# A change to a kernel

A Trainium2 kernel in raw Bass. Each change is traced through the code before it is run; then its result is given, and at the end why.

## The inputs

From the reference program:

~~~python
D_MODEL = 1024
BATCH = 1
SEQ = 256
DEPTH = 2
HEAD_DIM = 64
SB_HEADS = 4
NSA_HEADS = 8
NSA_GROUPS = 2
NSA_HPG = NSA_HEADS // NSA_GROUPS
NSA_BRANCHES = 3
MLA_HEADS = 4
MLA_NOPE = 64
MLA_ROPE = 32
MLA_V = 64
MLA_QK = MLA_NOPE + MLA_ROPE
MLA_Q_LORA = 256
MLA_KV_LORA = 128
ROPE_THETA = 10000.0
Q_BLOCK = 128
CMP_LEN = 32
CMP_STRIDE = 16
CMP_HIDDEN = 256
SEL_BLOCK = 64
SEL_TOPK = 16
N_LOCAL_BLOCKS = 2
WINDOW = 512
NUM_BUCKETS = 32
MAX_DISTANCE = 1024
N_MIXERS = 3
D_FF = 2816
N_EXPERTS = 8
TOP_K = 2
EXPERT_FF = 3584
N_DENSE_LAYERS = (DEPTH + 1) // 2
N_MOE_LAYERS = DEPTH // 2
EPS = 1e-6
NEG_INF = -1e30
FORCE = 1e30
SB_W = SB_HEADS * HEAD_DIM
NSA_QW = NSA_HEADS * HEAD_DIM
NSA_KVW = NSA_GROUPS * HEAD_DIM
IN_SPLITS = (SB_W, SB_W, SB_W,
             NSA_QW, NSA_KVW, NSA_KVW, NSA_KVW, NSA_KVW, NSA_KVW, NSA_KVW, NSA_HEADS * NSA_BRANCHES,
             MLA_Q_LORA, MLA_KV_LORA, MLA_ROPE,
             N_MIXERS * D_MODEL)
IN_COLS = sum(IN_SPLITS)
~~~

The reference program's inputs, by name, type and shape:

~~~text
x: float32 [1, 256, 1024]
rel_bias_table: float32 [32, 8]
mix_norm: float32 [2, 1024]
w_in: float32 [2, 1024, 5560]
b_gate: float32 [2, 3072]
sb_w_o: float32 [2, 256, 1024]
nsa_q_norm: float32 [2, 64]
nsa_k_norm: float32 [2, 3, 64]
nsa_cmp_pos: float32 [2, 2, 32, 64]
nsa_cmp_w1: float32 [2, 2, 2048, 256]
nsa_cmp_w2: float32 [2, 2, 256, 64]
nsa_w_o: float32 [2, 512, 1024]
mla_q_a_norm: float32 [2, 256]
mla_kv_a_norm: float32 [2, 128]
mla_w_uq: float32 [2, 256, 384]
mla_w_ukv: float32 [2, 128, 512]
mla_q_norm: float32 [2, 96]
mla_k_norm: float32 [2, 96]
mla_w_o: float32 [2, 256, 1024]
w_out: float32 [2, 1024, 1024]
ffn_norm: float32 [2, 1024]
dense_w_gate: float32 [1, 1024, 2816]
dense_w_up: float32 [1, 1024, 2816]
dense_w_down: float32 [1, 2816, 1024]
moe_router: float32 [1, 1024, 8]
moe_w_gate: float32 [1, 8, 1024, 3584]
moe_w_up: float32 [1, 8, 1024, 3584]
moe_w_down: float32 [1, 8, 3584, 1024]
~~~

## The kernel

This version passes the check below. Parts that the changes do not touch are left out, as marked.

~~~python
from contextlib import ExitStack
import concourse.bass as bass
from concourse import mybir
ALU = mybir.AluOpType
ACT = mybir.ActivationFunctionType
F32 = mybir.dt.float32
F32R = mybir.dt.float32r
U32 = mybir.dt.uint32
I32 = mybir.dt.int32
AX = mybir.AxisListType
P = 128
SEQ, D = 256, 1024
NT = SEQ // P
KD = D // P
DEPTH = 2
HD = 64
EPS = 1e-6
NEG = -1e30
SBQ, SBK, SBV = 0, 256, 512
NQ, KC, VC, KS, VS, KW, VW, NG = 768, 1280, 1408, 1536, 1664, 1792, 1920, 2048
CQ, CKV, KR, GATES = 2072, 2328, 2456, 2488
# ... lines 22 to 27 stand in the diff
FF_DENSE, FF_EXPERT, N_EXPERTS = 2816, 3584, 8
EXPERT_UNITS = FF_EXPERT // 512
DENSE_GROUPS = [(f, min(512, FF_DENSE - f)) for f in range(0, FF_DENSE, 512)]
SLOT = 4096
RING = 4
MOE_RING = 6
JOBS = ([("mla", i, hp) for i in range(NT) for hp in range(2)]
        + [(kind, i, r) for i in range(NT) for r in range(4) for kind in ("sel", "win")])
FIRST_SPARSE = {i: JOBS.index(("sel", i, 0)) for i in range(NT)}
# ... lines 37 to 82 stand in the diff
        seq += [("gate", u), ("down", u - 1), ("up", u)]
    return seq + [("down", units - 1)]
DENSE_CHUNKS = ffn_chunks(len(DENSE_GROUPS))
# ... lines 86 to 91 left out
SPLIT_BUFS = 3
PASSES_OF_RING = PAIR * len(EXPERT_CHUNKS) // MOE_RING
assert PASSES_OF_RING * MOE_RING == PAIR * len(EXPERT_CHUNKS) and DENSE_HALVES % SPLIT_BUFS == 0 and EXPERT_HALVES % SPLIT_BUFS == 0
# ... lines 95 to 106 stand in the diff
        def sem(name):
            return ctx.enter_context(nc.semaphore(name))
        ps = ctx.enter_context(nc.psum_tensor("ps", [P, 8, 512], F32))
        PROJ0 = RING * SLOT
# ... lines 111 to 114 left out
        PROBST0 = MT0 + 2048
        PCT0 = PROBST0 + 1024
        arena_at = -(-nc.sbuf_base // 32) * 32
        arena = sb("arena", [P, PCT0 + 1024])
        proj = arena[:, PROJ0:BIAS0].rearrange("p (t n) -> p t n", t=NT)
        bias = arena[:, BIAS0:TMP0].rearrange("p (h k) -> p h k", h=8)
        tmp = arena[:, TMP0:CMP0]
# ... lines 122 to 125 left out
        pcT = arena[:, PCT0:].rearrange("p (h q) -> p h q", h=8)
        def rounded(name, shape, at):
            return nc.alloc_sbuf_tensor_at(name, shape, F32R, offset=arena_at + 4 * at)
        w_hi = [rounded(f"w_hi{b}", [P, SLOT // 2], PROJ0 + b * (SLOT // 2)) for b in range(2)]
        w_lo = [rounded(f"w_lo{b}", [P, SLOT // 2], PROJ0 + SLOT + b * (SLOT // 2)) for b in range(2)]
        h_hi = rounded("h_hi", [P, KD, SEQ], PROJ0 + 2 * SLOT)
        h_lo = rounded("h_lo", [P, KD, SEQ], MT0)
# ... lines 133 to 142 left out
        hT = sb("hT", [P, KD, SEQ])
# ... lines 144 to 146 left out
        mqk = heads[:, 0:NT * 8 * MQ].rearrange("p (t h d) -> p t h d", t=NT, h=8)
        mv = heads[:, NT * 8 * MQ:].rearrange("p (t h d) -> p t h d", t=NT, h=4)
        probs = mqk[:, :, :, :].rearrange("p t h d -> p (t h d)").rearrange("p (b n) -> p b n", b=3)
        pcs = cmp_x[:, 0, 0:2, :].rearrange("p g (h n) -> p g h n", h=8)
        yT_at = -(-nc.sbuf_base // 32) * 32
# ... lines 152 to 157 stand in the diff
        stick_mask = sb("stick_mask", [P, 384])
        causal = sb("causal", [P, SEQ])
# ... lines 160 to 166 stand in the diff
        trig = sb("trig", [P, 2, NT, 16])
        bgate = sb("bgate", [12, 512])
        router = sb("router", [P, KD, N_EXPERTS])
        table = sb("table", [64, 8])
# ... lines 171 to 189 left out
        NS = 2 * N_EXPERTS + 1
        xTf = xT[:, :, :].rearrange("p a b -> p (a b)")
        slots, comb = (xTf[:, o:o + NT * NS].rearrange("p (t e) -> p t e", t=NT) for o in (0, 64))
# ... lines 193 to 208 left out
        stick_tmp = tmp.rearrange("p (h k) -> p h k", h=4)
        rvec = tmp[0:8, 0:512]
        onehot = tmp[0:33, 512:1024]
        bias_dram = nc.dram_tensor("bias_by_distance", (8, 512), F32, kind="Internal").ap()
# ... lines 213 to 218 stand in the diff
        bias_out, bias_in = sem("bias_out"), sem("bias_in")
        v_done, a_done, g_done = sem("vector_done"), sem("scalar_done"), sem("gpsimd_done")
        setup_pe, setup_dve = sem("setup_pe"), sem("setup_dve")
        sq_ready, sums_ready, rstd_ready, xn_ready = sem("sq_ready"), sem("sums_ready"), sem("rstd_ready"), sem("xn_ready")
        head_sq, head_sums, head_rstd, heads_normed = sem("head_sq"), sem("head_sums"), sem("head_rstd"), sem("heads_normed")
        cmp_x_ready = sem("cmp_x_ready")
        mla_in, mla_rope_in, mla_sq, mla_sums, mla_rstd, mla_ready = (
            sem("mla_in"), sem("mla_rope_in"), sem("mla_sq"), sem("mla_sums"), sem("mla_rstd"), sem("mla_ready"))
        ng_exp = sem("ng_exp")
        stick_out = sem("stick_out")
        keys_split = sem("keys_split")
        ch_ready, ch_exp, ch_act = sem("ch_ready"), sem("ch_exp"), sem("ch_act")
        ck_sums, ck_rstd, ck_ready = sem("ck_sums"), sem("ck_rstd"), sem("ck_ready")
        stick_z, stick_ln, stick_sp, stick_t, stick_w = (
            sem("stick_z"), sem("stick_ln"), sem("stick_sp"), sem("stick_t"), sem("stick_w"))
        cmp_s, cmp_e, cmp_p = sem("cmp_s"), sem("cmp_e"), sem("cmp_p")
# ... lines 235 to 240 stand in the diff
        act_turned, a_hi_ready, a_lo_ready = sem("act_turned"), sem("a_hi_ready"), sem("a_lo_ready")
        x_dense = sem("x_dense")
        route_pe, route_dve, route_exp, routed = sem("route_pe"), sem("route_dve"), sem("route_exp"), sem("routed")
        now_ready, pick_ready = sem("now_ready"), sem("pick_ready")
        gathered, gains_applied, e_hi_ready, e_lo_ready = sem("gathered"), sem("gains_applied"), sem("e_hi_ready"), sem("e_lo_ready")
        put_turned, putT_ready = sem("put_turned"), sem("putT_ready")
        ye_ready, ye_copied, spread, added = sem("ye_ready"), sem("ye_copied"), sem("spread"), sem("added")
        x_final, out_done = sem("x_final"), sem("out_done")
        def bank(key):
            return uses[key][0]
        def bank_taken_over(pe, key):
            b, n = uses[key]
            if n > 0:
                pe.wait_ge(bank_free[b], n)
        def bank_written(eng, key):
            b, n = uses[key]
            eng.wait_ge(bank_full[b], n + 1)
        def bank_read(eng, key):
            b, n = uses[key]
            eng.wait_ge(bank_free[b], n + 1)
        def slot_of(key):
# ... lines 262 to 278 stand in the diff
            return arena[:, s * SLOT:s * SLOT + k * w].rearrange("p (k w) -> p k w", k=k)
        block = ctx.enter_context(nc.Block())
        @block.sync
        def _(sp):
            def rows(ap):
# ... lines 284 to 290 stand in the diff
                elif kind == "wo":
                    bank_written(sp, (L, "y", NT - 1, 1, 2))
                elif kind == "wout":
                    bank_written(sp, (L, "out", NT - 1, 1))
                else:
                    sp.wait_ge(lo_ready, 2 * DENSE_CHUNKS.index((kind, key[2])) + 2)
            sp.dma_start(x[:, :, :], a["x"][0].rearrange("(t p) d -> p t d", p=P)).then_inc(x_in, 16)
# ... lines 298 to 307 stand in the diff
                    parts = [(slot_view(s, KD, w), rows(a["w_in"][L, :, c0:c0 + w]))]
                elif kind == "small":
                    v = slot_view(s, 1, 1536)[:, 0, :]
                    parts = [(v[:, 0:768].rearrange("p (k w) -> p k w", k=2), rows(a["mla_w_uq"][L])),
# ... lines 312 to 330 left out
                for dst, src in parts:
                    sp.dma_start(dst, src).then_inc(full, 16)
            def expert_loads(pair, first_expert, first=False):
                for o in range(PAIR):
                    for m, (kind, u) in enumerate(EXPERT_CHUNKS):
                        n = o * len(EXPERT_CHUNKS) + m
                        if not first or n >= MOE_RING:
                            sp.wait_ge(lo_ready, pair * (PAIR * EXPERT_HALVES) + (DENSE_HALVES + 2 * (n - MOE_RING + 1)))
# ... lines 339 to 346 left out
                        if kind == "down":
                            src = a["moe_w_down"][0, one, 512 * u:512 * u + 512, :]
                        else:
                            src = a["moe_w_" + kind][0, one, :, 512 * u:512 * u + 512]
                        sp.dma_start(expert_slot(n, *chunk_shape(kind, 512)),
                                     src.rearrange("e (k p) n -> p (e k) n", p=P)).then_inc(slot_full[slot_order[n % MOE_RING]], 16)
# ... lines 353 to 355 left out
            sp.wait_ge(routed, 2)
# ... lines 357 to 360 left out
            sp.wait_ge(x_final, 1)
            sp.dma_start(out[0].rearrange("(t p) d -> p t d", p=P), x[:, :, :]).then_inc(out_done, 16)
            sp.wait_ge(out_done, 16)
        @block.gpsimd
        def _(pool):
            g = [0]
            def link(ins):
                g[0] += 1
                ins.then_inc(g_done, 1)
                pool.wait_ge(g_done, g[0])
            link(nc.gpsimd.memset(gain_rows, 0.0))
            link(nc.gpsimd.memset(table[32:64, :], NEG))
# ... lines 373 to 380 stand in the diff
                                         base=0, pattern=[[-1, P]], channel_multiplier=1))
            link(nc.gpsimd.memset(stick_mask[:, :], 0.0))
            for c in (0, 256):
                link(nc.gpsimd.affine_select(out=stick_mask[:, c:c + P], in_=stick_mask[:, c:c + P],
                                             compare_op=ALU.is_ge, fill=NEG, base=-1, pattern=[[1, P]],
# ... lines 386 to 398 left out
            def inverse_norm(s, n, done):
                link(nc.gpsimd.tensor_scalar(s, s, 1.0 / n, EPS, ALU.mult, ALU.add))
                w = s.shape[-1]
                nc.gpsimd.tensor_tensor(s, s, mhalf[0:s.shape[0], 0:w], ALU.pow).then_inc(done, 1)
# ... lines 403 to 426 left out
        def _(act_e):
            c = [0]
            def link(ins):
                c[0] += 1
                ins.then_inc(a_done, 1)
                act_e.wait_ge(a_done, c[0])
            act = nc.scalar.activation
# ... lines 434 to 457 stand in the diff
                        act_e.wait_ge(x_in, 16)
                    elif N % 2:
                        bank_read(act_e, (N // 2, "out", t, 0))
                        bank_read(act_e, (N // 2, "out", t, 1))
                    else:
# ... lines 463 to 473 stand in the diff
                read_out(key, proj[:, t, c0:c0 + w], ps[:, bank(key), 0:w])
# ... lines 475 to 489 stand in the diff
                for t in range(NT):
                    key = (L, "xt", t, 0)
                    read_out(key, xT[:, 0:4, P * t:P * t + P], ps[:, bank(key), :].rearrange("p (j q) -> p j q", j=4))
                projection_out(L, 6, 0)
                for t in range(NT):
# ... lines 495 to 499 left out
                    nc.scalar.copy(mqk[:, t, 4:8, 0:HD], both[:, :, 0:HD]).then_inc(mla_in, 1)
                    nc.scalar.copy(mv[:, t, :, :], both[:, :, HD:P]).then_inc(bank_free[bank(key)], 1)
                for t in range(NT):
                    act_e.wait_ge(mla_in, NT * L + t + 1)
                    bank_read(act_e, (L, "uq", t))
                    act_e.wait_ge(mla_rope_in, L + 1)
                    act_e.wait_ge(*((head_sums, NT * L + NT) if t == 0 else (mla_sums, NT * L + 1)))
                    act(tmp[:, 0:768], mqk[:, t, :, :].rearrange("p h d -> p (h d)"), ACT.Square).then_inc(mla_sq, 1)
# ... lines 508 to 518 left out
                act(tmp, tmp, ACT.Ln, bias=1.0).then_inc(stick_ln, 1)
# ... lines 520 to 529 left out
                for hp in range(2):
                    key = (L, "sbo", hp)
                    act_e.wait_ge(stick_out, 2 * L + hp + 1)
                    nc.scalar.copy(yT[:, hp, :], ps[:, bank(key), 0:SEQ]).then_inc(bank_free[bank(key)], 1)
# ... lines 534 to 582 left out
            def ffn_rounded_parts(chunks, q0, n0, tiles, widths, landed, slot, gate_bank, turn_bank, extra=None):
# ... lines 584 to 590 left out
                for m, (kind, u) in enumerate(chunks):
                    rows, cols = chunk_shape(kind, widths[u])
                    src = slot(m, rows, cols).rearrange("p k w -> p (k w)")
# ... lines 594 to 623 left out
            def put_out(it):
                act_e.wait_ge(put_turned, it + 1)
                nc.scalar.copy(putT, ps[:, 1, 0:SEQ]).then_inc(putT_ready, 1)
            def gathered_rounded(it):
                for h in range(2):
                    act_e.wait_ge(gains_applied, it * 2 + (h + 1))
                    nc.scalar.copy(e_hi[:, 4 * h:4 * h + 4, :], gathered_f[h].rearrange("p (j s) -> p j s", j=4)).then_inc(e_hi_ready, 1)
            gathered_rounded(0)
            act_e.sem_inc(ye_ready, 1)
            def expert(pair, o):
# ... lines 634 to 643 left out
                nc.scalar.copy(ye[:, 0:512], ps[:, 4, :]).then_inc(ye_ready, 1)
# ... lines 645 to 654 left out
        def _(dve):
            c = [0]
            V = nc.vector
            def link(ins):
                c[0] += 1
                ins.then_inc(v_done, 1)
                dve.wait_ge(v_done, c[0])
# ... lines 662 to 668 left out
            def residual_norm(L, which, col):
                N = 2 * L + (which == "norm2")
                for t in range(NT):
# ... lines 672 to 678 stand in the diff
            def projection_out(L, c_, t):
                c0, w = CHUNKS[c_]
# ... lines 681 to 691 stand in the diff
                V.tensor_reduce(sums[:, t, 0:18], tmp[:, 0:1152].rearrange("p (h d) -> p h d", d=HD), AX.X, ALU.add)
                V.tensor_reduce(sums[:, t, 18:19], tmp[:, 1152:1408], AX.X, ALU.add)
                V.tensor_reduce(sums[:, t, 19:20], tmp[:, 1408:1536], AX.X, ALU.add).then_inc(head_sums, 1)
                dve.wait_ge(head_rstd, NT * L + t + 1)
                q = proj[:, t, NQ:NQ + 512].rearrange("p (g r d) -> p g r d", g=2, r=4)
                pairs = xn[:, t, 0:512].rearrange("p (r g d) -> p g r d", r=4, g=2)
                for g in range(2):
                    V.tensor_tensor(pairs[:, g], q[:, g], bc(sums[:, t, 4 * g:4 * g + 4], HD), ALU.mult)
                for c0, n, s0 in ((KS, 2, 12), (KW, 2, 16)):
                    v = proj[:, t, c0:c0 + n * HD].rearrange("p (h d) -> p h d", d=HD)
                    V.tensor_tensor(v, v, bc(sums[:, t, s0:s0 + n], HD), ALU.mult)
                V.tensor_scalar(proj[:, t, CQ:CQ + 256], proj[:, t, CQ:CQ + 256], sums[:, t, 18:19], None, ALU.mult)
                V.tensor_scalar(proj[:, t, CKV:CKV + P], proj[:, t, CKV:CKV + P], sums[:, t, 19:20], None,
                                ALU.mult).then_inc(heads_normed, 1)
            def turned_mixer_inputs(L, t):
# ... lines 707 to 710 left out
                V.tensor_scalar(xT[:, 4:8, q], ps[:, bank(key), :].rearrange("p (j q) -> p j q", j=4),
                                gains[:, g0 + G_Q:g0 + G_Q + 1], None, ALU.mult).then_inc(bank_free[bank(key)], 1)
# ... lines 713 to 715 left out
                for kv in range(2):
                    for g in range(2):
                        for par in range(2):
                            src = b[64 * g:64 * g + 64, (2 + kv) * P:(3 + kv) * P].rearrange("p (m j) -> p m j", j=2)
# ... lines 720 to 725 left out
            def latent_heads(L, t):
# ... lines 727 to 743 left out
                link(V.tensor_tensor(r[:, 3], x1, sin, ALU.mult))
                V.tensor_tensor(x1, r[:, 0], r[:, 1], ALU.subtract)
                V.tensor_tensor(x2, r[:, 2], r[:, 3], ALU.add).then_inc(mla_ready, 1)
# ... lines 747 to 760 stand in the diff
                link(V.reciprocal(flat, flat))
                projection_out(L, 5, 1)
# ... lines 763 to 768 stand in the diff
                    bank_read(dve, (L, "uq", t))
                    bank_read(dve, (L, "ukv", t))
# ... lines 771 to 794 left out
                V.tensor_copy(ckv_c[0:N_CMP, :, :], ps[0:N_CMP, bank(key), 0:4 * HD].rearrange("p (f d) -> p f d", f=4)).then_inc(bank_free[bank(key)], 1)
# ... lines 796 to 811 left out
                for h in range(4):
                    key = (L, "S", h)
                    bank_written(dve, key)
                    V.tensor_tensor(stick[:, h, :], stick[:, h, :], ps[:, bank(key), 0:384],
                                    ALU.subtract).then_inc(bank_free[bank(key)], 1)
# ... lines 817 to 819 left out
                if L == 0:
                    for h in range(8):
                        key = (0, "flip", h)
                        bank_written(dve, key)
                        V.tensor_copy(bias[:, h, :], ps[:, bank(key), 0:384]).then_inc(bank_free[bank(key)], 1)
# ... lines 825 to 853 left out
                for t in range(NT):
                    dve.wait_ge(gates_ready, NT * L + t + 1)
                    for h in range(2):
                        to = xn[:, t, 512 * h:512 * h + 512]
                        for m in range(3):
                            key = (L, "y", t, h, m)
                            gate = proj[:, t, GATES + D * m + 512 * h:GATES + D * m + 512 * h + 512]
# ... lines 861 to 917 left out
            def ffn_remainders(chunks, q0, n0, tiles, widths, slot, up_bank, turn_bank, extra=None):
# ... lines 919 to 933 left out
                for m, (kind, u) in enumerate(chunks):
                    rows, cols = chunk_shape(kind, widths[u])
                    src = slot(m, rows, cols).rearrange("p k w -> p (k w)")
# ... lines 937 to 1005 left out
            def pick_tokens(it, first=False):
# ... lines 1007 to 1010 left out
                V.tensor_copy(now[:, 2:4], comb[:, :, bass.ds(it, 1)].rearrange("p t o -> p (t o)")).then_inc(now_ready, 1)
# ... lines 1012 to 1017 left out
            def gathered_out(it):
# ... lines 1019 to 1023 left out
                for h in range(2):
                    dve.wait_ge(e_hi_ready, it * 2 + (h + 1))
                    V.tensor_tensor(e_lo[:, 4 * h:4 * h + 4, :], gathered_f[h].rearrange("p (j s) -> p j s", j=4),
                                    e_hi[:, 4 * h:4 * h + 4, :].bitcast(F32), ALU.subtract).then_inc(e_lo_ready, 1)
# ... lines 1028 to 1058 left out
        @block.tensor
        def _(pe):
            mm, turn = nc.tensor.matmul, nc.tensor.transpose
# ... lines 1062 to 1071 stand in the diff
                    ins = turn(ps[:, bank(key), P * j:P * j + P], xn[:, t, P * (4 * h + j):P * (4 * h + j + 1)], ident[:, :])
                done(ins, key)
            def turned_norm(L, which):
# ... lines 1075 to 1078 left out
                        turn_residual((L, which, t, h), t, h)
            def project(L, c, t):
                c0, w = CHUNKS[c]
# ... lines 1082 to 1099 stand in the diff
                pairs = [xn[:, t, P * r:P * r + P] for r in range(4)]
                sources = [[p[:, c0:c0 + P] for c0 in (SBQ, SBQ + P, SBK, SBK + P)], pairs,
                           [p[:, c0:c0 + P] for c0 in (KS, KW, KC, VC)],
# ... lines 1103 to 1109 left out
            def latent_up(L, t):
                small = slot_view(slot_of((L, "small")), 1, 1536)[:, 0, :]
# ... lines 1112 to 1122 left out
            def compress_hidden(L):
# ... lines 1124 to 1127 left out
                for kv in range(2):
                    weights_landed(pe, (L, "w1", kv))
                    w1 = slot_view(slot_of((L, "w1", kv)), 16, 256)
# ... lines 1131 to 1142 left out
            def compress_out(L):
                key = (L, "c2")
                small = slot_view(slot_of((L, "small")), 1, 1536)[:, 0, :]
# ... lines 1146 to 1155 left out
            def job_scores(L, j):
# ... lines 1157 to 1160 left out
                for h in range(2):
# ... lines 1162 to 1164 left out
                    else:
                        row = (8 if kind == "sel" else 9) + 2 * h
# ... lines 1167 to 1186 left out
            def job_value(L, j):
# ... lines 1188 to 1196 left out
                for h in range(2):
# ... lines 1198 to 1206 left out
                                 stop=(kind == "mla" and kc == i))
                    if kind == "win":
                        ins = mm(o, ckv_c[0:N_CMP, 2 + h, :], pcT[0:N_CMP, 4 * h + r, :], start=False, stop=True)
# ... lines 1210 to 1222 stand in the diff
                for t in range(NT):
                    bank_read(pe, (L, "xt", t, 0))
                for h in range(4):
# ... lines 1226 to 1250 left out
                for h in range(4):
# ... lines 1252 to 1256 left out
                    done(mm(b[:, SEQ:SEQ + P], tri_ge[:, :], stick_tmp[:, h, SEQ:SEQ + P], start=True, stop=True), key)
                if L == 0:
                    pe.wait_ge(bias_in, 16)
# ... lines 1260 to 1266 stand in the diff
                    key = (L, "sc", i)
                    bank_taken_over(pe, key)
                    for h in range(8):
# ... lines 1270 to 1304 left out
                wo = [slot_view(slot_of((L, "wo", k)), 4, D) for k in range(2)]
# ... lines 1306 to 1320 left out
                wout = [slot_view(slot_of((L, "wout", k)), 4, D) for k in range(2)]
# ... lines 1322 to 1332 left out
            def ffn(chunks, q0, n0, tiles, widths, hi, lo, gate_bank, up_bank, turn_bank, y_bank, before_last=None,
                    before_last_down=None, y_free=None, extra=None):
                T = len(tiles)
                def products(q, kind, u, half):
                    rows, cols = chunk_shape(kind, widths[u])
                    rows //= 2
                    wh, wl = (v[q % SPLIT_BUFS][:, 0:rows * cols].rearrange("p (k w) -> p k w", k=rows) for v in (w_hi, w_lo))
                    first = half == 0 and (kind != "down" or u == 0)
                    last = half == 1 and (kind != "down" or u == len(widths) - 1)
# ... lines 1342 to 1462 left out
def shape_constants():
# ... lines 1464 to 1469 left out
    onehot = np.zeros((33, 512), np.float32)
# ... lines 1471 to 1475 left out
    trig = np.stack([np.cos(ang), np.sin(ang)]).astype(np.float32)
    return onehot, np.ascontiguousarray(trig.reshape(2, NT, P, 16).transpose(2, 0, 1, 3))
def kernel(**inputs):
# ... lines 1479 to 1484 left out
    onehot, trig = shape_constants()
# ... lines 1486 to 1493 left out
~~~

## The check

Each version is built for the chip and then run in the instruction-level simulator with its race detector on. The run must end, and the outputs must be finite and agree with the reference within bounds. A version can fail by a data race, a semaphore race, a deadlock, NaN or inf, wrong values, a read of memory that it has not written, or a refusal by the build. The simulator fills memory that was never written with NaN and refuses most reads of bytes that still belong to an earlier tile. The race detector takes semaphore waits and drains, with what follows from them, as order. Queue order serves between TensorE's matmuls and transposes, except in the row-tile case below; on another engine it does not order a compute instruction's write after an earlier compute instruction's read, whatever the distance. It also counts as data races, when nothing orders them, two engines on one PSUM bank and 32-partition quadrant, reads included; two matmuls from different row tiles of one tiling mode into one bank and quadrant; and two Pool instructions in which different Q7 cores both read or both write the same 16 partitions, the cores being counted from each operand's start partition. A wait on an engine's compute instruction covers its earlier compute instructions. Most reads of SBUF or PSUM bytes last written under another tensor's name are refused, padding included.

## Change 1, to the kernel above

~~~diff
--- before.py
+++ after.py
@@ -22,6 +22,8 @@
 IN_COLS = 5560
 CHUNKS = [(c, min(512, GATES - c)) for c in range(0, GATES, 512)] + [(c, 512) for c in range(GATES, IN_COLS, 512)]
 N_MIX_CHUNKS = 5
+SPLIT_CHUNKS = 7
+IN_HALVES = 2 * SPLIT_CHUNKS
 N_CMP = 15
 CMP_ROWS = 2 * 16 + N_CMP
 MQ = 96
@@ -37,46 +39,52 @@
 LAG_TURN, LAG_PV = 2, 3
 STEPS = len(JOBS) + LAG_PV
 LATE_GATES = {2 + 3 * n: (8 + n // 2, n % 2) for n in range(6)}
-def pool_plan(order, banks):
-    assert len(set(order)) == len(order)
-    return {key: (banks[k % len(banks)], k // len(banks)) for k, key in enumerate(order)}
 def bank_uses():
-    turn, proj, score, outp = [], [], [], []
+    banks = {"turn": (0, 1), "proj": (2, 3), "score": (4, 5), "outp": (6, 7), "wide": (2, 3, 4, 5)}
+    turns, count, plan = {kind: 0 for kind in banks}, [0] * 8, {}
+    def use(kind, keys):
+        for key in keys:
+            b = banks[kind][turns[kind] % len(banks[kind])]
+            assert key not in plan
+            plan[key] = (b, count[b])
+            turns[kind] += 1
+            count[b] += 1
     for L in range(DEPTH):
-        turn += [(L, "norm1", t, h) for t in range(NT) for h in range(2)]
-        turn += [(L, "xt", t, b) for t in range(NT) for b in range(4)]
-        turn += [(L, "kct")]
-        turn += [(L, "mt", t, b) for t in range(NT) for b in range(2)]
+        use("turn", [(L, "norm1", t, h) for t in range(NT) for h in range(2)])
+        use("turn", [(L, "xt", t, b) for t in range(NT) for b in range(4)])
+        use("turn", [(L, "kct")])
+        use("turn", [(L, "mt", t, b) for t in range(NT) for b in range(2)])
         for j, (kind, i, r) in enumerate(JOBS):
             if j == FIRST_SPARSE[i]:
-                turn += [(L, "pc", i, h) for h in range(2)]
-            turn += [(L, "p", j)]
-        turn += [(L, "merge", t, h) for t in range(NT) for h in range(2)]
-        turn += [(L, "norm2", t, h) for t in range(NT) for h in range(2)]
-        proj += [(L, "proj", c, t) for c in range(7) for t in range(NT)]
-        proj += [(L, w, t) for t in range(NT) for w in ("uq", "ukv")]
-        proj += [(L, "c1"), (L, "c1t")] + [(L, "proj", 7, t) for t in range(NT)] + [(L, "c2")]
-        proj += [(L, "proj", *LATE_GATES[s]) for s in sorted(LATE_GATES)]
-        proj += [(L, "y", t, h, m) for t in range(NT) for h in range(2) for m in range(3)]
-        proj += [(L, "out", t, h) for t in range(NT) for h in range(2)]
-        score += [(L, "z", h) for h in range(4)] + [(L, "S", h) for h in range(4)]
-        score += [(L, "sc", i) for i in range(NT)] + [(L, "s", j) for j in range(len(JOBS))]
+                use("turn", [(L, "pc", i, h) for h in range(2)])
+            use("turn", [(L, "p", j)])
+        use("turn", [(L, "merge", t, h) for t in range(NT) for h in range(2)])
+        use("turn", [(L, "norm2", t, h) for t in range(NT) for h in range(2)])
+        use("wide", [(L, "proj", c, t) for c in range(SPLIT_CHUNKS) for t in range(NT)])
+        use("proj", [(L, w, t) for t in range(NT) for w in ("uq", "ukv")])
+        use("proj", [(L, "c1"), (L, "c1t")] + [(L, "proj", 7, t) for t in range(NT)] + [(L, "c2")])
+        use("proj", [(L, "proj", *LATE_GATES[s]) for s in sorted(LATE_GATES)])
+        use("proj", [(L, "y", t, h, m) for t in range(NT) for h in range(2) for m in range(3)])
+        use("proj", [(L, "out", t, h) for t in range(NT) for h in range(2)])
+        use("score", [(L, "z", h) for h in range(4)] + [(L, "S", h) for h in range(4)])
+        use("score", [(L, "sc", i) for i in range(NT)] + [(L, "s", j) for j in range(len(JOBS))])
         if L == 0:
-            outp += [(L, "flip", h) for h in range(8)]
-        outp += [(L, "sbo", hp) for hp in range(2)] + [(L, "mlao", i, hp) for i in range(NT) for hp in range(2)]
-        outp += [(L, "nsao", i, r) for i in range(NT) for r in range(4)]
-    plan = {}
-    for order, banks in ((turn, (0, 1)), (proj, (2, 3)), (score, (4, 5)), (outp, (6, 7))):
-        plan.update(pool_plan(order, banks))
+            use("outp", [(L, "flip", h) for h in range(8)])
+        use("outp", [(L, "sbo", hp) for hp in range(2)] + [(L, "mlao", i, hp) for i in range(NT) for hp in range(2)])
+        use("outp", [(L, "nsao", i, r) for i in range(NT) for r in range(4)])
     return plan
 def weight_chunks():
-    seq = []
+    seq, slots = [], []
     for L in range(DEPTH):
-        seq += [(L, "in", c) for c in range(7)] + [(L, "small"), (L, "w1", 0), (L, "w1", 1)]
-        seq += [(L, "in", c) for c in range(7, 11)] + [(L, "wo", 0), (L, "wo", 1), (L, "wout", 0), (L, "wout", 1)]
+        seq += [(L, "in", c) for c in range(SPLIT_CHUNKS)] + [(L, "small"), (L, "w1", 0), (L, "w1", 1)]
+        slots += [0, 1, 2, 0, 1, 2, 0] + [1, 2, 3]
+        seq += [(L, "in", c) for c in range(SPLIT_CHUNKS, 11)] + [(L, "wo", 0), (L, "wo", 1), (L, "wout", 0), (L, "wout", 1)]
+        slots += [0, 1, 2, 3] + [0, 1, 2, 3]
         if L == 0:
             seq += [(L, kind, g) for kind, g in DENSE_CHUNKS]
-    return seq
+            slots += [m % RING for m in range(len(DENSE_CHUNKS))]
+    assert len(seq) == len(slots)
+    return seq, slots
 def ffn_chunks(units):
     seq = [("gate", 0), ("up", 0)]
     for u in range(1, units):
@@ -95,12 +103,12 @@
 G_MIX, G_FFN, G_LAYER = 0, DEPTH * KD, 2 * DEPTH * KD
 G_Q, G_KCMP, G_KSEL, G_KWIN, G_QA, G_KVA, G_PER_LAYER = 0, 1, 2, 3, 4, 6, 7
 G_ROWS = G_LAYER + DEPTH * G_PER_LAYER
-SMALL_IN = 16 * (8 + 8 * DEPTH)
+GAINS_IN, SMALL_IN = 16 * (2 + 6 * DEPTH), 16 * (6 + 2 * DEPTH)
 def trunk(nc, a, out):
     uses = bank_uses()
-    chunk_seq = weight_chunks()
+    chunk_seq, chunk_slots = weight_chunks()
     chunk_no = {key: n for n, key in enumerate(chunk_seq)}
-    slot_no = {key: n % RING for n, key in enumerate(chunk_seq)}
+    slot_no = dict(zip(chunk_seq, chunk_slots))
     with ExitStack() as ctx:
         def sb(name, shape, dt=F32):
             return ctx.enter_context(nc.sbuf_tensor(name, shape, dt))
@@ -152,6 +160,9 @@
         yT = sb("yT", [P, 8, SEQ])
         w_hi.append(nc.alloc_sbuf_tensor_at("w_hi2", [P, SLOT // 2], F32R, offset=heads_at))
         w_lo.append(nc.alloc_sbuf_tensor_at("w_lo2", [P, SLOT // 2], F32R, offset=yT_at))
+        n_hi, n_lo = w_hi[2][:, :].rearrange("p (k q) -> p k q", k=KD), h_lo
+        in_hi = [rounded(f"in_hi{b}", [P, SLOT // 2], 3 * SLOT + b * (SLOT // 2)) for b in range(2)]
+        in_lo = [w_lo[2], rounded("in_lo1", [P, SLOT // 2], PROBST0)]
         ident = sb("ident", [P, P])
         tri_ge = sb("tri_ge", [P, P])
         ones = sb("ones", [P, P])
@@ -160,7 +171,7 @@
         gain_rows = pcT[:, 0, :]
         pos_rows = pcT[0:64, 1, :]
         rope_tmp = pcT[:, 0:4, :]
-        flip = pcT[:, 4, :]
+        flip = sb("flip", [P, P])
         gains = sb("gains", [P, 64])
         posT = sb("posT", [P, 4, 16])
         mla_gain = sb("mla_gain", [P, DEPTH, 2, MQ])
@@ -213,6 +224,7 @@
         bank_full = [sem(f"bank{b}_full") for b in range(8)]
         bank_free = [sem(f"bank{b}_free") for b in range(8)]
         slot_full = [sem(f"slot{s}_full") for s in range(MOE_RING)]
+        gains_in = sem("gains_in")
         small_in = sem("small_in")
         x_in = sem("x_in")
         consts_ready = sem("consts_ready")
@@ -235,6 +247,8 @@
         max_ready, exp_ready, probs_ready, pv_done = sem("max_ready"), sem("exp_ready"), sem("probs_ready"), sem("pv_done")
         gates_ready, merged, x_mixed = sem("gates_ready"), sem("merged"), sem("x_mixed")
         h_hi_ready, h_lo_ready = sem("h_hi_ready"), sem("h_lo_ready")
+        n_hi_ready, n_lo_ready = sem("n_hi_ready"), sem("n_lo_ready")
+        in_hi_ready, in_lo_ready, in_used = sem("in_hi_ready"), sem("in_lo_ready"), sem("in_used")
         hi_ready, lo_ready = sem("hi_ready"), sem("lo_ready")
         half_done = sem("half_done")
         silu_done, act_ready = sem("silu_done"), sem("act_ready")
@@ -262,17 +276,25 @@
             return slot_no[key]
         landed_value, slot_total = [], [0] * MOE_RING
         for n, key in enumerate(chunk_seq):
-            slot_total[n % RING] += 16 * {"small": 4, "wo": 3}.get(key[1], 1)
-            landed_value.append(slot_total[n % RING])
+            slot_total[slot_no[key]] += 16 * {"small": 4, "wo": 3}.get(key[1], 1)
+            landed_value.append(slot_total[slot_no[key]])
         def weights_landed(pe, key):
-            n = chunk_no[key]
-            pe.wait_ge(slot_full[n % RING], landed_value[n])
+            pe.wait_ge(slot_full[slot_no[key]], landed_value[chunk_no[key]])
         def expert_slot(n, k, w):
             o = slot_at[slot_order[n % MOE_RING]]
             return arena[:, o:o + k * w].rearrange("p (k w) -> p k w", k=k)
         def expert_landed(eng, pair, n):
             s = slot_order[n % MOE_RING]
             eng.wait_ge(slot_full[s], pair * (16 * PASSES_OF_RING) + (slot_total[s] + 16 * (n // MOE_RING + 1)))
+        def projection_half_used(eng, L, j):
+            if j % 2:
+                bank_written(eng, (L, "proj", j // 2, NT - 1))
+            else:
+                eng.wait_ge(in_used, L * SPLIT_CHUNKS + (j // 2 + 1))
+        def projection_half(L, j):
+            w = KD // 2 * CHUNKS[j // 2][1]
+            o = slot_of((L, "in", j // 2)) * SLOT + w * (j % 2)
+            return arena[:, o:o + w], w
         def chunk_shape(kind, w):
             return (w // P, D) if kind == "down" else (KD, w)
         def slot_view(s, k, w):
@@ -284,7 +306,9 @@
                 return ap.rearrange("(k p) n -> p k n", p=P)
             def chunk_free(key):
                 L, kind = key[0], key[1]
-                if kind == "in":
+                if kind == "in" and key[2] < SPLIT_CHUNKS:
+                    sp.wait_ge(in_lo_ready, L * IN_HALVES + 2 * key[2] + 2)
+                elif kind == "in":
                     bank_written(sp, (L, "proj", key[2], NT - 1))
                 elif kind in ("small", "w1"):
                     bank_written(sp, (L, "c2"))
@@ -298,10 +322,21 @@
             for n, key in enumerate(chunk_seq):
                 L, kind = key[0], key[1]
                 if n == 1:
-                    sp.wait_ge(small_in, SMALL_IN)
-                if n >= RING:
-                    chunk_free(chunk_seq[n - RING])
-                s = n % RING
+                    sp.dma_start(table[0:32, :], a["rel_bias_table"]).then_inc(small_in, 16)
+                    sp.dma_start(onehot, a["bucket_onehot"]).then_inc(small_in, 16)
+                    sp.dma_start(pos_rows, a["nsa_cmp_pos"].rearrange("l k (m j) d -> (l k m) (j d)", j=2)).then_inc(small_in, 16)
+                    sp.dma_start(trig[:, :, :, :], a["rope_tables"]).then_inc(small_in, 16)
+                    sp.dma_start(bgate[:, :], a["b_gate"].rearrange("l (c n) -> (l c) n", n=512)).then_inc(small_in, 16)
+                    sp.dma_start(router[:, :, :], a["moe_router"][0].rearrange("(k p) e -> p k e", p=P)).then_inc(small_in, 16)
+                    for l_ in range(DEPTH):
+                        sp.dma_start(mla_gain[:, l_, 0, :], a["mla_q_norm"][l_].partition_broadcast(P)).then_inc(small_in, 16)
+                        sp.dma_start(mla_gain[:, l_, 1, :], a["mla_k_norm"][l_].partition_broadcast(P)).then_inc(small_in, 16)
+                s = slot_no[key]
+                before = [k for k in chunk_seq[:n] if slot_no[k] == s]
+                if before:
+                    chunk_free(before[-1])
+                if kind == "w1" and s == 3:
+                    bank_written(sp, (L, "proj", SPLIT_CHUNKS - 1, NT - 1))
                 full = slot_full[s]
                 if kind == "in":
                     c0, w = CHUNKS[key[2]]
@@ -373,8 +408,8 @@
             link(nc.gpsimd.memset(ident[:, :], 0.0))
             link(nc.gpsimd.affine_select(out=ident[:, :], in_=ident[:, :], compare_op=ALU.not_equal, fill=1.0,
                                          base=0, pattern=[[-1, P]], channel_multiplier=1))
-            link(nc.gpsimd.memset(flip, 0.0))
-            link(nc.gpsimd.affine_select(out=flip, in_=flip, compare_op=ALU.not_equal, fill=1.0,
+            link(nc.gpsimd.memset(flip[:, :], 0.0))
+            link(nc.gpsimd.affine_select(out=flip[:, :], in_=flip[:, :], compare_op=ALU.not_equal, fill=1.0,
                                          base=-(P - 1), pattern=[[1, P]], channel_multiplier=1))
             link(nc.gpsimd.memset(ones[:, :], 1.0))
             link(nc.gpsimd.affine_select(out=tri_ge[:, :], in_=ones[:, :], compare_op=ALU.is_ge, fill=0.0,
@@ -434,24 +469,16 @@
             def read_out(key, dst, src):
                 bank_written(act_e, key)
                 nc.scalar.copy(dst, src).then_inc(bank_free[bank(key)], 1)
-            act_e.dma_start(table[0:32, :], a["rel_bias_table"]).then_inc(small_in, 16)
-            act_e.dma_start(onehot, a["bucket_onehot"]).then_inc(small_in, 16)
-            act_e.dma_start(pos_rows, a["nsa_cmp_pos"].rearrange("l k (m j) d -> (l k m) (j d)", j=2)).then_inc(small_in, 16)
-            act_e.dma_start(trig[:, :, :, :], a["rope_tables"]).then_inc(small_in, 16)
-            act_e.dma_start(bgate[:, :], a["b_gate"].rearrange("l (c n) -> (l c) n", n=512)).then_inc(small_in, 16)
-            act_e.dma_start(router[:, :, :], a["moe_router"][0].rearrange("(k p) e -> p k e", p=P)).then_inc(small_in, 16)
             act_e.wait_ge(g_done, 1)
-            act_e.dma_start(gain_rows[G_MIX:G_MIX + 16, :], a["mix_norm"].rearrange("l (r c) -> (l r) c", c=P)).then_inc(small_in, 16)
-            act_e.dma_start(gain_rows[G_FFN:G_FFN + 16, :], a["ffn_norm"].rearrange("l (r c) -> (l r) c", c=P)).then_inc(small_in, 16)
+            act_e.dma_start(gain_rows[G_MIX:G_MIX + 16, :], a["mix_norm"].rearrange("l (r c) -> (l r) c", c=P)).then_inc(gains_in, 16)
+            act_e.dma_start(gain_rows[G_FFN:G_FFN + 16, :], a["ffn_norm"].rearrange("l (r c) -> (l r) c", c=P)).then_inc(gains_in, 16)
             for L in range(DEPTH):
                 r = G_LAYER + L * G_PER_LAYER
                 for half in (0, HD):
-                    act_e.dma_start(gain_rows[r + G_Q:r + G_Q + 1, half:half + HD], a["nsa_q_norm"][L:L + 1, :]).then_inc(small_in, 16)
-                    act_e.dma_start(gain_rows[r + G_KCMP:r + G_KCMP + 3, half:half + HD], a["nsa_k_norm"][L]).then_inc(small_in, 16)
-                act_e.dma_start(gain_rows[r + G_QA:r + G_QA + 2, :], a["mla_q_a_norm"][L].rearrange("(r c) -> r c", c=P)).then_inc(small_in, 16)
-                act_e.dma_start(gain_rows[r + G_KVA:r + G_KVA + 1, :], a["mla_kv_a_norm"][L:L + 1, :]).then_inc(small_in, 16)
-                act_e.dma_start(mla_gain[:, L, 0, :], a["mla_q_norm"][L].partition_broadcast(P)).then_inc(small_in, 16)
-                act_e.dma_start(mla_gain[:, L, 1, :], a["mla_k_norm"][L].partition_broadcast(P)).then_inc(small_in, 16)
+                    act_e.dma_start(gain_rows[r + G_Q:r + G_Q + 1, half:half + HD], a["nsa_q_norm"][L:L + 1, :]).then_inc(gains_in, 16)
+                    act_e.dma_start(gain_rows[r + G_KCMP:r + G_KCMP + 3, half:half + HD], a["nsa_k_norm"][L]).then_inc(gains_in, 16)
+                act_e.dma_start(gain_rows[r + G_QA:r + G_QA + 2, :], a["mla_q_a_norm"][L].rearrange("(r c) -> r c", c=P)).then_inc(gains_in, 16)
+                act_e.dma_start(gain_rows[r + G_KVA:r + G_KVA + 1, :], a["mla_kv_a_norm"][L:L + 1, :]).then_inc(gains_in, 16)
             def residual_squares(N):
                 for t in range(NT):
                     if N == 0:
@@ -463,11 +490,12 @@
                         act_e.wait_ge(x_dense, t + 1)
                     act(xn[:, t, :], x[:, t, :], ACT.Square, accum_out=ssum[:, t:t + 1]).then_inc(sq_ready, 1)
             residual_squares(0)
-            act_e.wait_ge(setup_dve, 1)
-            act_e.dma_start(bias_dram, rvec).then_inc(bias_out, 16)
-            act_e.wait_ge(bias_out, 16)
-            toeplitz = bass.AP(bias_dram.tensor, 0, [[1, P], [512, 8], [1, 384]])
-            act_e.dma_start(bias, toeplitz).then_inc(bias_in, 16)
+            def bias_to_sbuf():
+                act_e.wait_ge(setup_dve, 1)
+                act_e.dma_start(bias_dram, rvec).then_inc(bias_out, 16)
+                act_e.wait_ge(bias_out, 16)
+                toeplitz = bass.AP(bias_dram.tensor, 0, [[1, P], [512, 8], [1, 384]])
+                act_e.dma_start(bias, toeplitz).then_inc(bias_in, 16)
             def projection_out(L, c, t):
                 c0, w = CHUNKS[c]
                 key = (L, "proj", c, t)
@@ -475,15 +503,34 @@
             def mixers(L):
                 if L > 0:
                     residual_squares(2 * L)
-                for c_ in range(N_MIX_CHUNKS):
-                    projection_out(L, c_, 0)
-                for t in range(NT):
+                def projection_rounded(j):
+                    weights_landed(act_e, (L, "in", j // 2))
+                    if j >= 2:
+                        projection_half_used(act_e, L, j - 2)
+                    src, w = projection_half(L, j)
+                    nc.scalar.copy(in_hi[j % 2][:, 0:w], src).then_inc(in_hi_ready, 1)
+                def head_squares(t):
                     for c_ in range(1, N_MIX_CHUNKS):
                         bank_read(act_e, (L, "proj", c_, t))
                     if t == 1:
                         act_e.wait_ge(head_sums, NT * L + 1)
                     act(tmp[:, 0:1152], proj[:, t, NQ:NQ + 1152], ACT.Square).then_inc(head_sq, 1)
                     act(tmp[:, 1152:1536], proj[:, t, CQ:CQ + 384], ACT.Square).then_inc(head_sq, 1)
+                for j in range(2):
+                    projection_rounded(j)
+                for t in range(NT):
+                    for h in range(2):
+                        bank_read(act_e, (L, "norm1", t, h))
+                        v = (slice(None), slice(4 * h, 4 * h + 4), slice(P * t, P * t + P))
+                        nc.scalar.copy(n_hi[v], hT[v]).then_inc(n_hi_ready, 1)
+                for j in range(2, IN_HALVES):
+                    projection_rounded(j)
+                    if j % 2 and j // 2 <= N_MIX_CHUNKS:
+                        projection_out(L, j // 2 - 1, 0)
+                    if j // 2 > N_MIX_CHUNKS:
+                        head_squares(j % 2)
+                    if L == 0 and j == 4:
+                        bias_to_sbuf()
                 for t in range(NT):
                     act(ngate[:, t, :], proj[:, t, NG:NG + 24], ACT.Exp, scale=-1.0).then_inc(ng_exp, 1)
                 projection_out(L, 5, 0)
@@ -672,7 +719,7 @@
                     dve.wait_ge(rstd_ready, NT * N + t + 1)
                     V.tensor_scalar(xn[:, t, :], x[:, t, :], ssum[:, t:t + 1], None, ALU.mult).then_inc(xn_ready, 1)
                 if N == 0:
-                    setup()
+                    setup_gains()
                 for t in range(NT):
                     for h in range(2):
                         turned_with_gains((L, which, t, h), hT[:, 4 * h:4 * h + 4, P * t:P * t + P], col + 4 * h)
@@ -681,11 +728,13 @@
                 key = (L, "proj", c_, t)
                 bank_written(dve, key)
                 V.tensor_copy(proj[:, t, c0:c0 + w], ps[:, bank(key), 0:w]).then_inc(bank_free[bank(key)], 1)
-            def setup():
+            def setup_gains():
                 dve.wait_ge(setup_pe, 1)
                 link(V.tensor_copy(gains[:, :], ps[:, 6, 0:64]))
+            def setup_small():
+                dve.wait_ge(setup_pe, 2)
                 V.tensor_copy(posT[:, :, :].rearrange("p a b -> p (a b)"), ps[:, 6, P:P + 64])
-                dve.wait_ge(setup_pe, 2)
+                dve.wait_ge(setup_pe, 3)
                 V.tensor_copy(rvec, ps[0:8, 7, :]).then_inc(setup_dve, 1)
             def head_norms(L, t):
                 dve.wait_ge(head_sq, 2 * (NT * L + t) + 2)
@@ -747,14 +796,22 @@
             def mixers(L):
                 residual_norm(L, "norm1", G_MIX + KD * L)
                 g0 = G_LAYER + L * G_PER_LAYER
-                for c_ in range(N_MIX_CHUNKS):
-                    projection_out(L, c_, 1)
-                for t in range(NT):
-                    bank_read(dve, (L, "proj", 4, t))
-                    ins = V.tensor_copy(mqk[:, t, 4:8, HD:MQ], proj[:, t, KR:KR + 32].unsqueeze(1).to_broadcast([P, 4, 32]))
-                ins.then_inc(mla_rope_in, 1)
-                for t in range(NT):
-                    head_norms(L, t)
+                for t in range(NT):
+                    for h in range(2):
+                        v = (slice(None), slice(4 * h, 4 * h + 4), slice(P * t, P * t + P))
+                        dve.wait_ge(n_hi_ready, 4 * L + 2 * t + h + 1)
+                        V.tensor_tensor(n_lo[v], hT[v], n_hi[v].bitcast(F32), ALU.subtract).then_inc(n_lo_ready, 1)
+                for j in range(IN_HALVES):
+                    src, w = projection_half(L, j)
+                    dve.wait_ge(in_hi_ready, L * IN_HALVES + j + 1)
+                    V.tensor_tensor(in_lo[j % 2][:, 0:w], src, in_hi[j % 2][:, 0:w].bitcast(F32),
+                                    ALU.subtract).then_inc(in_lo_ready, 1)
+                    if j % 2 and 1 <= j // 2 <= N_MIX_CHUNKS:
+                        projection_out(L, j // 2 - 1, 1)
+                    if j // 2 > N_MIX_CHUNKS:
+                        head_norms(L, j % 2)
+                    if L == 0 and j == 2:
+                        setup_small()
                 dve.wait_ge(ng_exp, NT * L + NT)
                 flat = ngate[:, :, :].rearrange("p t n -> p (t n)")
                 link(V.tensor_scalar(flat, flat, 1.0, None, ALU.add))
@@ -763,6 +820,10 @@
                 for t in range(NT):
                     turned_mixer_inputs(L, t)
                 projection_out(L, 6, 1)
+                for t in range(NT):
+                    bank_read(dve, (L, "proj", 4, t))
+                    ins = V.tensor_copy(mqk[:, t, 4:8, HD:MQ], proj[:, t, KR:KR + 32].unsqueeze(1).to_broadcast([P, 4, 32]))
+                ins.then_inc(mla_rope_in, 1)
                 for t in range(NT):
                     latent_heads(L, t)
                 for t in range(NT):
@@ -1062,10 +1123,12 @@
             def done(ins, key):
                 ins.then_inc(bank_full[bank(key)], 1)
             pe.wait_ge(consts_ready, 1)
-            pe.wait_ge(small_in, SMALL_IN)
-            turn(ps[:, 6, 0:P], gain_rows, ident[:, :])
-            turn(ps[:, 6, P:P + 64], pos_rows, ident[0:64, 0:64]).then_inc(setup_pe, 1)
-            mm(ps[0:8, 7, :], table[0:33, 0:8], onehot, start=True, stop=True).then_inc(setup_pe, 1)
+            pe.wait_ge(gains_in, GAINS_IN)
+            turn(ps[:, 6, 0:P], gain_rows, ident[:, :]).then_inc(setup_pe, 1)
+            def setup_small():
+                pe.wait_ge(small_in, SMALL_IN)
+                turn(ps[:, 6, P:P + 64], pos_rows, ident[0:64, 0:64]).then_inc(setup_pe, 1)
+                mm(ps[0:8, 7, :], table[0:33, 0:8], onehot, start=True, stop=True).then_inc(setup_pe, 1)
             def turn_residual(key, t, h):
                 bank_taken_over(pe, key)
                 for j in range(4):
@@ -1082,18 +1145,42 @@
                 key = (L, "proj", c, t)
                 bank_taken_over(pe, key)
                 weights_landed(pe, (L, "in", c))
-                if c == 0:
-                    for h in range(2):
-                        bank_read(pe, (L, "norm1", t, h))
                 wv = slot_view(slot_of((L, "in", c)), KD, w)
                 b = ps[:, bank(key), 0:w]
+                for k in range(KD):
+                    mm(b, hT[:, k, P * t:P * t + P], wv[:, k, :], start=(k == 0), stop=False)
+                done(add_gate_bias(L, c, b), key)
+            def add_gate_bias(L, c, b):
+                row = 6 * L + c - N_MIX_CHUNKS
+                return mm(b, ident[0:12, row:row + 1].to_broadcast([12, P]), bgate[0:12, :], start=False, stop=True)
+            def project_split(L, c):
+                w = CHUNKS[c][1]
+                rows = KD // 2
+                keys = [(L, "proj", c, t) for t in range(NT)]
                 gate = c >= N_MIX_CHUNKS
-                for k in range(KD):
-                    ins = mm(b, hT[:, k, P * t:P * t + P], wv[:, k, :], start=(k == 0), stop=(k == KD - 1 and not gate))
-                if gate:
-                    row = 6 * L + c - N_MIX_CHUNKS
-                    ins = mm(b, ident[0:12, row:row + 1].to_broadcast([12, P]), bgate[0:12, :], start=False, stop=True)
-                done(ins, key)
+                for half in range(2):
+                    j = 2 * c + half
+                    wh, wl = (v[j % 2][:, 0:rows * w].rearrange("p (k w) -> p k w", k=rows) for v in (in_hi, in_lo))
+                    pe.wait_ge(in_hi_ready, L * IN_HALVES + j + 1)
+                    for t in range(NT):
+                        if half == 0:
+                            bank_taken_over(pe, keys[t])
+                        if c == 0:
+                            pe.wait_ge(n_lo_ready, 4 * L + 2 * t + half + 1)
+                        for k in range(rows):
+                            for n, part in enumerate((n_hi, n_lo)):
+                                mm(ps[:, bank(keys[t]), 0:w], part[:, rows * half + k, P * t:P * t + P], wh[:, k, :],
+                                   start=(half == 0 and k == 0 and n == 0), stop=False)
+                    pe.wait_ge(in_lo_ready, L * IN_HALVES + j + 1)
+                    for t in range(NT):
+                        b = ps[:, bank(keys[t]), 0:w]
+                        for k in range(rows):
+                            last = half == 1 and k == rows - 1 and not gate
+                            ins = mm(b, n_hi[:, rows * half + k, P * t:P * t + P], wl[:, k, :], start=False, stop=last)
+                        if half == 1:
+                            done(add_gate_bias(L, c, b) if gate else ins, keys[t])
+                    if half == 0:
+                        ins.then_inc(in_used, 1)
             def turn_mixer_inputs(L, t):
                 pe.wait_ge(heads_normed, NT * L + t + 1)
                 p = proj[:, t, :]
@@ -1210,13 +1297,13 @@
                 ins.then_inc(pv_done, 1)
             def mixers(L):
                 turned_norm(L, "norm1")
-                for c in range(6):
-                    for t in range(NT):
-                        project(L, c, t)
+                for c in range(SPLIT_CHUNKS - 1):
+                    project_split(L, c)
+                    if L == 0 and c == 0:
+                        setup_small()
                 for t in range(NT):
                     turn_mixer_inputs(L, t)
-                for t in range(NT):
-                    project(L, 6, t)
+                project_split(L, SPLIT_CHUNKS - 1)
                 for t in range(NT):
                     latent_up(L, t)
                 compress_hidden(L)
@@ -1260,7 +1347,7 @@
                     for h in range(8):
                         key = (0, "flip", h)
                         bank_taken_over(pe, key)
-                        done(mm(ps[:, bank(key), 0:384], flip, bias[:, h, :], start=True, stop=True), key)
+                        done(mm(ps[:, bank(key), 0:384], flip[:, :], bias[:, h, :], start=True, stop=True), key)
                 bank_read(pe, (L, "kct"))
                 pe.wait_ge(keys_split, L + 1)
                 for i in range(NT):
~~~

### Trace

1. Hunks, in order.
 - Constants: SPLIT_CHUNKS 7, IN_HALVES 14.
 - bank_uses: a "wide" kind over banks 2..5, with counts per bank. weight_chunks: an explicit slot list.
 - GAINS_IN and SMALL_IN split one DMA count over two semaphores.
 - Aliases: n_hi = w_hi[2] (heads), n_lo = h_lo (MT0), in_hi in slot 3, in_lo on w_lo[2] (yT) and on PROBST0.
 - flip moves from pcT[:, 4, :] to its own tensor.
 - New semaphores gains_in, n_hi_ready, n_lo_ready, in_hi_ready, in_lo_ready, in_used.
 - slot totals follow slot_no; helpers projection_half_used and projection_half.
 - SP: chunk_free for split chunks, small DMAs moved to n == 1, a w1 wait.
 - Pool: flip[:, :].
 - ACT: gains DMAs stay, bias_to_sbuf is deferred, rounding loops are added.
 - DVE: setup splits in two, remainder loops are added, the mqk rope copy moves later.
 - PE: setup_small comes after chunk 0, project_split is new.

2. DMA counts. gains_in receives 2 DMAs, plus per layer 2 halves x 2 and 2 more, which is 6: 16 * (2 + 6 * 2) = 224. small_in receives 6, plus 2 per layer: 16 * (6 + 2 * 2) = 160. Both constants agree with the printed starts, so neither wait hangs or passes early.

3. Slots. Layer 0: in0..in6 go to 0,1,2,0,1,2,0, small to 1, w1 to 2 and 3, in7..10 to 0..3, wo/wout to 0..3. Is slot 3 written by DMA while in_hi lives there? w1,1 waits `bank_written(sp, (L, "proj", SPLIT_CHUNKS - 1, NT - 1))`, which is the last reader of in_hi, and ACT's rounding of j=13 lies before it through in_hi_ready. In layer 0 it has no predecessor in the slot, so this wait does the work. in3 into slot 0 waits in_lo_ready 2, meaning DVE has read both halves of in0, and DVE had waited for ACT's read of them. Sound.

4. Banks. Wide turns give c0 banks 2,3; c1 banks 4,5; c2 banks 2,3; and so on to c6 banks 2,3. The second use of bank 2 waits bank_free[2] >= 1. ACT reads out c0 t0 at j=3 (`j % 2 and j // 2 <= 5`), DVE c0 t1 at its j=3. c1's drain is at j=5, c4's at j=11. After c6, "uq" takes bank 2 with a count from the same per-bank table. Counts continue across kinds.

5. Deadlock through the rounding loop? ACT j=0,1 need only weights. n_hi needs norm1's banks read. ACT j=2 waits in_used 1, given by PE after half 0 of c0, which needs in_hi_ready 1, n_lo_ready 1 and 3, in_lo_ready 1. DVE supplies n_lo after n_hi_ready, then in_lo j=0. ACT j=3 waits bank_written proj 0 t1, and PE needs in_lo_ready 2, DVE's j=1, which waits in_hi_ready 2. No loop. bias_to_sbuf after j=4 waits setup_dve, given by DVE after j=2 and setup_pe 3, which PE gives after c0. It progresses. At j=12 DVE's head_norms waits head_sq 2, given by ACT after its j=12, which waits in_used 6 (PE, c5 half 0, needing in_lo_ready 11, given before). It closes.

6. Extent of in_lo[1]. `rounded("in_lo1", [P, SLOT // 2], PROBST0)` holds 2048 words. PCT0 = PROBST0 + 1024, and the arena ends at PCT0 + 1024. So in_lo1 covers PROBST0..PROBST0+2048, all of probsT and all of pcT, and it just fits in the arena. n_lo at MT0 has 8 * 256 = 2048 words and stops at PROBST0.

7. Who else lives in pcT during the first projection? gain_rows = pcT[:, 0, :], words PCT0..+127. pos_rows = pcT[0:64, 1, :], words PCT0+128..+255 on partitions 0..63. flip left, rope_tmp is used later.
 gain_rows: PE turns it before `setup_pe` 1; DVE's setup_gains waits that before norm1's gains, well ahead of its j=1. Ordered.

8. pos_rows: SP issues `sp.dma_start(pos_rows, ...)` with small_in at n == 1. DVE at j=1 computes w = 4 * 512 = 2048 and writes `in_lo[j % 2][:, 0:w]`, all 2048 words, over pos_rows. Its only new wait is `in_hi_ready` 2. ACT reached that through x_in for the squares and weights_landed for in0 (slot_full[0]); nothing there waits small_in. DVE's earlier waits are rstd_ready, setup_pe 1 (PE behind gains_in and consts_ready), its own v_done, bank_full for the norm1 banks, n_hi_ready and in_hi_ready 1. None of them carries small_in.
 Does SP's order help? pos_rows is issued after in0 on the same queue, and the Trainium skill's DMA page states that only the completion semaphore orders a DMA's landing. small_in is first waited by PE in setup_small, after project_split(0, 0).

9. The consequence. PE's c0 half 1 waits `in_lo_ready` 2, so DVE's j=1 write always precedes `turn(ps[:, 6, P:P + 64], pos_rows, ...)` in setup_small. Either the DMA landed first and its positions are overwritten, or it lands later over in_lo1 words that PE reads as wl. The DMA write and the DVE write share bytes with no chain either way, so this is a write-write race on every schedule. The DMA write against PE's reads of wl is unordered too. The same overlap would make a later read meet another tensor's name, but that follows the unordered pair.

10. Remaining places. onehot and rvec in tmp: head_squares writes tmp at ACT j=12, after bias_out's wait. table's and trig's small DMAs target separate tensors. in_lo[0] on yT: layer 1's j=0 write comes after norm1, which follows the "y" products that consumed yT. n_hi on heads: the mqk rope copy now stands after `projection_out(L, 6, 1)`, whose bank_written covers PE's last n_hi read; ACT's mla copies also follow "uq" banks. in_hi operands are F32R written by a copy, in_lo by a subtract, both onto same-type partners. ident[0:12, row] with bgate is kept as before; bgate arrives under small_in and is first used at c5, after setup_small. flip costs only 512 bytes per partition.

11. Weighing. The counts, slots, banks and waits hold up. The fault is pos_rows left inside pcT while in_lo1 spans it, with flip alone moved out. The refused read or wrong positions would come later than the unordered DMA and DVE writes, so a data race is the forecast, with a stale-name read as the second possibility.

Verdict before the run: it fails with a data race (chance of passing: 4 in 100).

### Result

The version failed with a data race.

~~~text
RaceCondition: Single-core race (core 0)
WRITE(in_lo1_63) without proper synchronization with prior op WRITE(arena) that updates small_in to 48, but this WRITE only waited on small_in >= 0. The prior op is SDMA packets on HWDGE queue of SP (qSPDynamicHW) engines 0,1,2,3,4,5,6,7,8,9,10,11,12,13,14,15 (#4 on engine 0).
Prior Instruction I-71 :  SP DMACopy out=[dt.float32@arena_set+36080:[[36976, 64], [1, 128]]] in=[dt.float32@in_nsa_cmp_pos_dram_set:[[128, 64], [1, 128]]] queue=qSPDynamicHW mode=Copy oob_is_err=True cce_op=AluOpType.bypass single_packet=False ant_dge_precooked=False  update:S[small_in]+=16
Current Instruction I-2979 : DVE TensorTensor wait:S[in_hi_ready]>=2 out=[dt.float32r@in_lo1_63_set:[[2048, 128], [1, 2048]]] in=[dt.float32@arena_set+2048:[[36976, 128], [1, 2048]], dt.float32@in_hi1_62_set:[[2048, 128], [1, 2048]]] op=AluOpType.subtract  update:S[in_lo_ready]++1
~~~

## Trying a fix

Step 8 found it: the third `small_in` DMA, to 48, writes `pos_rows` at arena word 36080, inside `in_lo1`, against DVE's subtract waiting only `in_hi_ready` 2. `pos_rows` must leave that span; `tmp` words 1024..1151 sit beside `onehot`, with the same reader time.

~~~diff
--- before.py
+++ after.py
@@ -170,5 +170,5 @@
         causal = sb("causal", [P, SEQ])
         gain_rows = pcT[:, 0, :]
-        pos_rows = pcT[0:64, 1, :]
+        pos_rows = tmp[0:64, 1024:1152]
         rope_tmp = pcT[:, 0:4, :]
         flip = sb("flip", [P, P])
~~~

`in_lo1` no longer shares bytes with a DMA still in flight. PE reads the new `pos_rows` in `setup_small`, before c1, and ACT's first printed write to `tmp`, `head_squares` at j=12, follows c1's banks; `rvec` and `onehot` end at word 1024. No space or count changes. `gain_rows` stays safe behind `setup_pe` 1. The risk is a second fault that this race hid in the later aliases or in left-out lines. Chance of passing: 72 in 100.

The patched version passed the check.

The run confirms that moving `pos_rows` removes the race, and that the slots, banks and waits of the change pass the check; the patched version was not run on a chip. The patch cures the fault: the load and DVE's subtract no longer share bytes. It adds no wait and gives up no overlap and no part of the change.

## Why change 1 failed

The message shows that this write had waited for nothing on `small_in`, and the DMA page of the Trainium skill has the rule: the ordering a kernel author has is the completion semaphore, and once its full increment has arrived, the data has landed. Before the change PE waited for SMALL_IN ahead of its set-up reads, the only printed writes to pcT that early were the set-up's own, and in_lo1 did not exist. A chip would be harmed: positions that landed early are overwritten before PE turns them, while a late landing leaves raw positions among remainders that PE may read.

The trace in hindsight. Step 8 decided it, on the extent from step 6, and both hold. Step 4's bank numbers hold for layer 0 only: the turns run on across layers, and 14 wide uses leave layer 1's c0 on banks 4 and 5, c1 on 2 and 3, and c6 on 4 and 5; the 31 other "proj" uses of layer 0 put layer 1's first "uq" on bank 3. In step 10 the claims about layer 1's write over yT and about ACT's mla copies rest partly on left-out lines. The pass of the patched version, with only pos_rows moved, settles for the simulator the doubts about slots, banks, deadlock and the tmp users. The runs give no result about stale names in the failing version.

To carry over. When a scratch tensor is laid over an arena region earlier in the program than before, list every setup view in its full extent, and check that the new write is ordered, directly or through other engines' waits, after each view's load and its last read, above all when that DMA's wait has been moved later.
